# A change to a kernel

A Trainium2 kernel in Tile. Each change is traced through the code before it is run; then its result is given, and at the end why.

## The inputs

From the reference program:

~~~python
D_MODEL = 1024
BATCH = 1
SEQ = 4096
DEPTH = 1
ATTN_HEADS = 8
ATTN_KV_HEADS = 2
ATTN_HEAD_DIM = 64
Q_PER_KV = ATTN_HEADS // ATTN_KV_HEADS
WINDOW = 128
ATTN_BLOCK = WINDOW
ATTN_WIDTH = ATTN_HEADS * ATTN_HEAD_DIM
KV_WIDTH = ATTN_KV_HEADS * ATTN_HEAD_DIM
HGRN_HEADS = 4
HGRN_KEY_DIM = 128
HGRN_VAL_DIM = 128
HGRN_WIDTH = HGRN_HEADS * HGRN_VAL_DIM
HGRN_KEY_WIDTH = HGRN_HEADS * HGRN_KEY_DIM
HGRN_CHUNK = 32
MIX_WIDTH = ATTN_WIDTH + HGRN_WIDTH
IN_SPLITS = [ATTN_WIDTH, KV_WIDTH, KV_WIDTH, HGRN_KEY_WIDTH, HGRN_KEY_WIDTH, HGRN_WIDTH, HGRN_WIDTH]
IN_WIDTH = sum(IN_SPLITS)
N_GROUPS = 4
EXPERTS_PER_GROUP = 8
N_EXPERTS = N_GROUPS * EXPERTS_PER_GROUP
TOP_K = 2
EXPERT_FF = D_MODEL // 4
NORM_EPS = 1e-6
NEG_INF = -1e30
kernel_name = "hymba_swa_sink_hgrn2_hmoe_layer"
_drawn_inputs = setup_inputs
def setup_inputs(seed: int = 0) -> dict:
    key = jax.random.key(seed)
    ks = jax.random.split(key, 24)
    f32 = jnp.float32
    L, D = DEPTH, D_MODEL
    def nrm(k, shape, scale):
        return jax.random.normal(k, shape, f32) * scale
    return {
        "x": nrm(ks[0], (BATCH, SEQ, D), 1.0),
        "c": nrm(ks[1], (BATCH, D), 1.0),
        "ln1_pre": 1.0 + nrm(ks[2], (L, D), 0.02),
        "ln1_post": 1.0 + nrm(ks[3], (L, D), 0.02),
        "ln2_pre": 1.0 + nrm(ks[4], (L, D), 0.02),
        "ln2_post": 1.0 + nrm(ks[5], (L, D), 0.02),
        "w_ada": nrm(ks[6], (L, D, 6 * D), 0.25 * D ** -0.5),
        "b_ada": nrm(ks[7], (L, 6 * D), 0.01),
        "w_in": nrm(ks[8], (L, D, IN_WIDTH), D ** -0.5),
        "attn_sinks": nrm(ks[9], (L, ATTN_HEADS), 0.5),
        "attn_out_norm": 1.0 + nrm(ks[10], (L, ATTN_WIDTH), 0.02),
        "hgrn_lb": nrm(ks[11], (L + 1, HGRN_KEY_WIDTH), 0.1),
        "hgrn_out_norm": 1.0 + nrm(ks[12], (L, HGRN_WIDTH), 0.02),
        "w_out": nrm(ks[13], (L, MIX_WIDTH, D), MIX_WIDTH ** -0.5),
        "w_router_group": nrm(ks[14], (L, D, N_GROUPS), D ** -0.5),
        "b_router_group": nrm(ks[15], (L, N_GROUPS), 0.01),
        "w_router_expert": nrm(ks[16], (L, D, N_EXPERTS), D ** -0.5),
        "b_router_expert": nrm(ks[17], (L, N_EXPERTS), 0.01),
        "w_exp_gate": nrm(ks[18], (L, N_EXPERTS, D, EXPERT_FF), D ** -0.5),
        "w_exp_up": nrm(ks[19], (L, N_EXPERTS, D, EXPERT_FF), D ** -0.5),
        "w_exp_down": nrm(ks[20], (L, N_EXPERTS, EXPERT_FF, D), EXPERT_FF ** -0.5),
    }
def setup_inputs(seed=0):
    import zlib
    import numpy as np
    out = dict(_drawn_inputs(seed))
    spreads = {}
    factors = {'ln1_pre': 4.386,
     'ln1_post': 5.681,
     'ln2_post': 29.891,
     'attn_sinks': 26.608,
     'attn_out_norm': 5.927,
     'hgrn_lb': 8.0,
     'hgrn_out_norm': 7.603,
     'b_router_group': 8.0,
     'b_router_expert': 5.51}
    for name, (base, spread) in spreads.items():
        noise = np.random.default_rng([zlib.crc32(name.encode()), seed]).standard_normal(out[name].shape)
        drawn = base * np.exp(spread * noise) if base else spread * noise
        out[name] = __import__('jax').numpy.asarray(drawn.astype(out[name].dtype))
    for name, factor in factors.items():
        out[name] = (out[name] * factor).astype(out[name].dtype)
    return out
~~~

## The kernel

This version passes the check below. Parts that the changes do not touch are left out, as marked.

~~~python
import math
from contextlib import ExitStack
import concourse.bass as bass
import concourse.tile as tile
from concourse import mybir
from concourse.masks import make_identity
from concourse._compat import with_exitstack
F32 = mybir.dt.float32
F16 = mybir.dt.float16
FR = mybir.dt.float32r
BF = mybir.dt.bfloat16
I32 = mybir.dt.int32
# ... lines 13 to 17 left out
PSUM = bass.MemoryType.PSUM
DRAM = bass.MemoryType.DRAM
P = 128
D = 1024
# ... lines 22 to 24 left out
class Clock:
    DMA = 360.0
    LAG = {"PE": 110.0, "Activation": 150.0, "DVE": 127.0, "Pool": 100.0, "dma": 150.0}
    def __init__(self):
        self.at, self.wr, self.use, self.slot, self.count, self.last, self.tags = {}, {}, {}, {}, {}, {}, {}
# ... lines 30 to 54 left out
    def place(self, t):
# ... lines 56 to 60 left out
        self.last[slot] = t.name
        self.wr[t.name] = []
    def note(self, ins):
        eng, op = str(ins.engine).split(".")[-1], str(ins.opcode)
        rd = [s for s in map(self.span, ins.ins) if s]
# ... lines 66 to 133 left out
WAIT = "wait"
# ... lines 135 to 137 left out
    def add(self, line, first=False):
        self.live.insert(0 if first else len(self.live), [line, self.clock.at.get("PE", 0.0), False, ()])
# ... lines 140 to 158 left out
    def run(self, line=None):
# ... lines 160 to 174 left out
class Ring:
# ... lines 176 to 186 left out
    def take(self):
        return (yield from take([self]))[1]
    def drop(self, *tiles):
        self.gone.update(t.tensor.name for t in tiles)
def take(rings):
    while True:
        R = next((R for R in rings if R.free()), None)
        if R is None:
            yield WAIT
            continue
        yield [R.next()[1]]
        if R.free():
            pool, name, bufs = R.next()
            t = pool.tile(R.shape, R.dt, name=name, bufs=bufs)
            R.out.append(t.tensor.name)
            R.clock.place(t.tensor)
            return R, t
# ... lines 204 to 207 left out
    def tile(self, shape, dt):
        n = 1
        for d in shape[1:]:
            n *= d
        words = -(-n * SIZE.get(dt, 4) // 4)
        self.used += words
        t = self.flat[:shape[0], self.used - words:self.used].bitcast(dt)
        dims = "abcd"[:len(shape) - 1]
        return t.rearrange("p (%s) -> p %s" % (" ".join(dims), " ".join(dims)), **dict(zip(dims[1:], shape[2:])))
class Layer:
    def __init__(self, tc, a, T):
        self.caps = self.CAPS
        self.clock = Clock()
        self.tc, self.nc, self.a, self.T = tc, self.clock.wrap(tc.nc), a, T
# ... lines 222 to 229 left out
    def no_dep(self, ins, kind, reason):
        for j in self.issued.get(kind, []):
            self.tc.declare_no_dep(ins.ins, j.ins, reason=reason)
    def copy(self, dst, src, scale=None):
        at, n = self.clock.at, src.free_size()
        if at.get("Activation", 0.0) + n / 1.2 + 50 <= at.get("DVE", 0.0) + n / 0.96 + 66:
            return self.nc.scalar.activation(dst, src, AF.Copy, scale=1.0 if scale is None else scale)
        if scale is None:
            return self.nc.vector.tensor_copy(dst, src)
        return self.nc.vector.tensor_scalar_mul(dst, src, scale)
    def mul(self, dst, a, b, late):
        at, n = self.clock.at, dst.free_size()
        late = late or at.get("Pool", 0.0) + 2.15 * n > at.get("DVE", 0.0) + n / 0.96 + 1500
        (self.nc.vector if late else self.nc.gpsimd).tensor_tensor(dst, a, b, op=ALU.mult)
    def scatter(self, dst, idx, src, kind, reason, **kw):
        self.nc.gpsimd.memset(self.spacer, 0.0)
        i = self.nc.gpsimd.indirect_dma_start(
            out=dst, out_offset=bass.IndirectOffsetOnAxis(ap=idx, axis=0), in_=src, in_offset=None, **kw)
        self.no_dep(i, kind, reason)
        self.issued.setdefault(kind, []).append(i)
        return i
    def gather(self, dst, src, idx, **kw):
        return self.nc.gpsimd.indirect_dma_start(
            out=dst, out_offset=None, in_=src, in_offset=bass.IndirectOffsetOnAxis(ap=idx, axis=0), **kw)
    def rstd(self, pool, ss, n, width, name, bufs=None, also=None):
        nc, m = self.nc, ss.shape[0]
        v = pool.tile([P, n], F32, name=name + "v", bufs=bufs)[:m]
        if also is None:
# ... lines 258 to 263 left out
    def setup(self, ctx):
        tc, nc = self.tc, self.nc
        self.dram = ctx.enter_context(tc.tile_pool(name="dram", bufs=1, space=DRAM))
        NT, T = self.NT, self.T
        d = self.dram
        self.hg_d = [d.tile([P, 512], F32, name=f"hg_d{i}") for i in range(NT)]
# ... lines 270 to 278 stand in the diff
        self.ident = cst.tile([P, P], F32, name="ident")
        make_identity(nc, self.ident)
        self.mhalf = cst.tile([P, 4], F32, name="mhalf")
        nc.vector.memset(self.mhalf, -0.5)
        self.cum = cst.tile([P, 36], BF, name="cum")
        self.eord = cst.tile([P, 32], I32, name="eord")
        self.place = cst.tile([P, 2, 32], F32, name="place")
        self.pm = cst.tile([32, 32], F32, name="pm")
        self.cap = cst.tile([P, 32], BF, name="cap")
        self.trows = cst.tile([P, 1], I32, name="trows")
        self.spacer = cst.tile([1, 1], F32, name="spacer")
    def pools(self, ctx):
# ... lines 291 to 294 left out
        cst = ctx.enter_context(tc.tile_pool(name="b_c", bufs=1))
# ... lines 296 to 300 left out
        self.nc.scalar.activation(dst_hi, src, AF.Copy, scale=scale)
        self.nc.vector.scalar_tensor_tensor(dst_lo, src, scale, dst_hi, op0=ALU.mult, op1=ALU.subtract)
    def pow2floor(self, t):
        ti = t.bitcast(I32)
        self.nc.vector.tensor_scalar(ti, ti, 0x7F800000, None, op0=ALU.bitwise_and)
    def start(self, ip, w16h, load_x, h_sum, h_norm, h_flip, h_split, consts):
        nc, a, it, sw, isw, bA, bB, bnd = self.nc, self.a, self.it, self.sw, self.isw, self.bA, self.bB, self.bnd
        ps_j, ps_t, ps_s, ps_o = self.ps
        H, NW = 256, 4
# ... lines 310 to 312 left out
        nc.scalar.dma_start(bt[:, 0], a["b_ada"][0, 0:D].rearrange("(k p) -> p k", p=P))
        nc.scalar.dma_start(bt[:, 1], a["b_ada"][0, D:2 * D].rearrange("(k p) -> p k", p=P))
        nc.scalar.dma_start(bt[:, 2], a["ln1_pre"][0].rearrange("(k p) -> p k", p=P))
        wav = a["w_ada"][0].rearrange("(p k) n -> p k n", k=KC)
        order = "aawawxawawawawaww"
        was, wss, done, rows = [], [], {"a": 0, "w": 0}, []
        queue = list(order)
# ... lines 320 to 335 left out
                    wss.append(ip.tile([P, 2048], F32, name="ws", bufs=NW))
# ... lines 337 to 354 left out
        def ada(c):
            if c % 2 == 0:
                rows.append((ps_s, ps_j)[c // 4].tile([1, 2, H], F32, name=("ps_s", "ps_j")[c // 4]))
# ... lines 358 to 449 left out
    def g_side(self, mp, pool, w16a):
# ... lines 451 to 454 left out
        H = 256
# ... lines 456 to 538 left out
    def out_scales(self, mp, load, loaded, no):
# ... lines 540 to 557 left out
        rows = am[:, :KC * n].rearrange("p (k i) -> p k i", i=n)
# ... lines 559 to 587 left out
    def sweep1(self, w16a):
        tc, nc, a, T = self.tc, self.nc, self.a, self.T
        NB = 2 * P
        NBLK = T // NB
        with ExitStack() as ctx:
            ent = ctx.enter_context
            cst = ent(tc.tile_pool(name="m_cst", bufs=1))
# ... lines 595 to 644 left out
            def h_sum(b):
# ... lines 646 to 648 left out
                for t in range(2):
                    junk = (hT[:, 2 * t:2 * t + 2].rearrange("p k u n -> p (k u n)") if b else
# ... lines 651 to 655 left out
            def h_flip(b, kk):
                pt = st["pt", b, kk] = ps_t.tile([P, 2, NB], F32, name="ps_t")
# ... lines 658 to 667 left out
                    nc.vector.tensor_scalar(hf[:, k2], st["pt", b, kk][:, k2], bA[:, k:k + 1], bB[:, k:k + 1],
                                            op0=ALU.mult, op1=ALU.add)
# ... lines 670 to 838 left out
                    Sn = hg.tile([P, 4, P], F32, name="S", bufs=2)
# ... lines 840 to 867 left out
            with tc.tile_pool(name="i_p", bufs=1) as ip:
# ... lines 869 to 873 left out
            S0 = hg.tile([P, 4, P], F32, name="S", bufs=2)
# ... lines 875 to 963 left out
    def g_wo(self):
# ... lines 965 to 976 left out
        for k in range(KC):
            ws = staged[k]
# ... lines 979 to 985 left out
    def sweep2(self, w16a):
        tc, nc, a, T, NT = self.tc, self.nc, self.a, self.T, self.NT
        NB = 2 * P
        NBLK = T // NB
        RB = 4
        batch = [RB * i for i in range(NT // RB)] + [NT - 2, NT]
        c16, st = self.c16, self.st2
        with ExitStack() as ctx:
            ent = ctx.enter_context
            cst = ent(tc.tile_pool(name="n_cst", bufs=1, reuse_waits="tile"))
# ... lines 996 to 1006 left out
            down, idi = const([P, 8], F32, "down"), const([P, NT], I32, "idi")
# ... lines 1008 to 1016 left out
            for i, t in ((1, A2), (2, B2), (0, G1)):
                nc.sync.dma_start(t, self.mod_d[i].to_broadcast([P, D]))
            nc.sync.dma_start(br[:, 0:4], self.bcast(a["b_router_group"], 4))
            nc.sync.dma_start(br[:, 4:36], self.bcast(a["b_router_expert"], 32))
            def g_const():
                jp = op.tile([P, P], I32, name="xr")
# ... lines 1023 to 1027 left out
                nc.gpsimd.iota(down, pattern=[[-1, 8]], base=8, channel_multiplier=0,
# ... lines 1029 to 1052 left out
                nc.scalar.activation(wr16[:, :, 0], wr, AF.Copy, scale=rs[:, 6:7])
                yield
                nc.vector.scalar_tensor_tensor(wr16[:, :, 1], wr, rs[:, 6:7], wr16[:, :, 0],
                                               op0=ALU.mult, op1=ALU.subtract)
# ... lines 1057 to 1067 stand in the diff
                for r in range(32):
                    nc.gpsimd.memset(self.cap[:, r:r + 1], float(self.caps[r]))
                st["fill"] = True
            def g_attn(n):
# ... lines 1072 to 1075 left out
                mix = op.tile([P, D], F32, name="mix")
# ... lines 1077 to 1128 left out
                def tr(g, kb):
# ... lines 1130 to 1132 left out
                    pt = ps_t.tile([P, 4, P], F32, name="ps_t")
# ... lines 1134 to 1174 left out
                for kk in (1, 0):
# ... lines 1176 to 1180 left out
                    pt = ps_t.tile([P, 4, P], F32, name="ps_t")
# ... lines 1182 to 1208 left out
            def g_post(n):
# ... lines 1210 to 1227 left out
                if late:
                    junk = op.tile([P, D], F32, name="mix")
                else:
                    hT = at.tile([P, 2, KC, P], F16, name="h2T", bufs=2)
                    junk = hT[:, 0].rearrange("p k n -> p (k n)")
# ... lines 1233 to 1245 left out
                def half(kk):
                    yield [h2, "ps_t"]
                    pt = ps_t.tile([P, 4, P], F32, name="ps_t")
# ... lines 1249 to 1254 left out
                if late:
                    other = half(1)
# ... lines 1257 to 1283 left out
                pl = ps_s.tile([P, 2, 36], F32, name="ps_s")
# ... lines 1285 to 1293 left out
            def g_route(m):
# ... lines 1295 to 1297 left out
                n0, B = batch[m], batch[m + 1] - batch[m]
                def tile(shape, dt, name, bufs=1):
                    return st["end", m].tile(shape, dt) if end else rt.tile(shape, dt, name=name, bufs=bufs)
# ... lines 1301 to 1304 left out
                def first(dst, s, v, vmax, n, fi):
# ... lines 1306 to 1319 left out
                gm = tile([P, 6, RB], F32, "gm")[:, :, :B]
                sf = tile([P, 3, RB], F32, "sf")[:, :, :B]
# ... lines 1322 to 1326 left out
                g1 = tile([P, RB, 4], F32, "g1")[:, :B]
                yield from first(g1, sf[:, 2], l4, gm[:, 0], 4, fi)
                nc.scalar.activation(ge, ge, AF.Exp)
                yield
                et = big[:, 0, :B].rearrange("p b (e g) -> p b e g", g=4)
                nc.vector.tensor_tensor(et, lg[:, :, 4:36].rearrange("p b (g e) -> p b e g", g=4),
                                        g1[:, :, None, :].to_broadcast([P, B, 8, 4]), op=ALU.mult)
                yield
                nc.vector.tensor_reduce(es, et, axis=AX.X, op=ALU.add)
                nc.vector.tensor_reduce(gm[:, 1], ge, axis=AX.X, op=ALU.add)
                for c in range(2):
                    yield
                    nc.vector.tensor_reduce(gm[:, 2 + c], es, axis=AX.X, op=ALU.max)
                    if c == 0:
                        nc.vector.reciprocal(gm[:, 1], gm[:, 1])
                    yield
                    yield from first(o8[:, c], sf[:, c], es, gm[:, 2 + c], 8, fi)
# ... lines 1344 to 1347 left out
                oh = (st["lgs", m].rearrange("p b e -> p (b e)").bitcast(BF)[:, :64 * RB]
                      .rearrange("p (c b e) -> p c b e", c=2, e=32)[:, :, :B])
                for c in range(2):
                    nc.vector.tensor_tensor(oh[:, c].rearrange("p b (g e) -> p b g e", g=4),
                                            g1.rearrange("p b (g o) -> p b g o", o=1).to_broadcast([P, B, 4, 8]),
                                            o8[:, c][:, :, None, :].to_broadcast([P, B, 4, 8]), op=ALU.mult)
                mm = tile([P, RB, 36], BF, "mm")[:, :B]
# ... lines 1355 to 1360 left out
                pr = ps_s.tile([P, RB, 36], F32, name="ps_s")[:, :B]
                nc.tensor.matmul(pr, before, mm, start=True, stop=False)
                nc.tensor.matmul(pr, ones, cum[:, None, :].to_broadcast([P, B, 36]), start=False, stop=B == 1)
                for j in range(B - 1):
# ... lines 1365 to 1371 stand in the diff
                    nc.vector.tensor_reduce(cs, mm.rearrange("p b e -> p e b"), axis=AX.X, op=ALU.add)
                nc.scalar.activation(gm[:, 3], gm[:, 3], AF.Exp)
                for c in range(2):
                    nc.vector.scalar_tensor_tensor(sf[:, c], sf[:, 2], 8.0, sf[:, c], op0=ALU.mult, op1=ALU.add)
                nc.vector.tensor_scalar(sf[:, 2], sf[:, 2], -float(T), float(4 * T), op0=ALU.mult, op1=ALU.add)
                nc.vector.tensor_scalar(sf[:, 0:2], sf[:, 0:2], -float(T), float(40 * T), op0=ALU.mult, op1=ALU.add)
                ev = big[:, :, :B]
# ... lines 1379 to 1383 left out
                for c in range(2):
                    nc.vector.tensor_reduce(gm[:, 4 * c], ev[:, c], axis=AX.X, op=ALU.add)
                nc.vector.tensor_reduce(gm[:, 5], g1, axis=AX.X, op=ALU.add)
                yield
# ... lines 1388 to 1393 stand in the diff
                nc.vector.tensor_scalar_add(gm[:, 4], gm[:, 3], 1.0)
                yield
                nc.vector.reciprocal(gm[:, 4], gm[:, 4])
                yield
                nc.vector.tensor_mul(pl[:, :, 0, 2], gm[:, 1], gm[:, 4])
                yield
                nc.vector.tensor_mul(pl[:, :, 1, 2], pl[:, :, 0, 2], gm[:, 3])
                nc.vector.tensor_add(cum, cum, cs)
                if m == max(0, NT // RB - 2):
# ... lines 1403 to 1406 left out
                for b in range(B):
                    for c in range(2):
                        self.scatter(self.tab_d, sl[:, c, b:b + 1], pl[:, b, c], "tab", "other rows of the table")
                        yield rest
                    self.scatter(self.list_d, sl[:, 2, b:b + 1], idi[:, n0 + b:n0 + b + 1], "list",
                                 "other rows of the list")
# ... lines 1413 to 1417 left out
            def g_order():
# ... lines 1419 to 1422 left out
                ei, ef = cut(32, 2, I32), cut(32, 2)
# ... lines 1424 to 1429 left out
                pi, pj, pt = cut(P, 1, I32), cut(P, 1), cut(P, 1)
# ... lines 1431 to 1442 left out
                same, gl = cut(32, 32), cut(32, 4)
# ... lines 1444 to 1505 left out
            w = rt.tile([P, 2, RB, 32], F32, name="big").rearrange("p c b e -> p (c b e)")[:32, :P]
            nc.vector.tensor_copy(w, counts().to_broadcast([32, P]))
            pv = ps_s.tile([P, 32], F32, name="ps_s")
            nc.tensor.matmul(pv, w, self.pm, start=True, stop=True)
            nc.vector.tensor_copy(self.place[:, 1], pv)
    CAPS = (384,384,384, 368, 352, 352, 320, 272, 384, 352, 336, 304, 304, 288, 256, 256,
            352, 304, 304, 288, 272, 256, 256, 256, 320, 288, 256, 256, 256, 256, 256, 256)
    def order(self, cp, rp, rps):
        nc, T, NT = self.nc, self.T, self.NT
        cnt = self.place[:, 1]
        one = rp.tile([P, 32], F32, name="one")
        nc.vector.memset(one, 1.0)
        ov = rp.tile([P, 32], F32, name="ov")
        nc.vector.tensor_sub(ov, cnt, self.cap)
        nc.vector.tensor_scalar(ov, ov, 0.0, 127.0, op0=ALU.max, op1=ALU.add)
        oi = rp.tile([P, 32], I32, name="oi")
# ... lines 1522 to 1524 left out
        oc = self.oc = rp.tile([P, 33], F32, name="oc")
        nc.vector.memset(oc[:, 0:1], 0.0)
        nc.vector.tensor_tensor_scan(oc[:, 1:33], one, ov, 0.0, ALU.mult, ALU.add)
        self.nover = cp.tile([P, 1], I32, name="nover")
        nc.vector.tensor_copy(self.nover, oc[:, 32:33])
        gsz = rp.tile([P, 4], F32, name="gsz")
        nc.vector.tensor_reduce(gsz, cnt.rearrange("p (g e) -> p g e", e=8), axis=AX.X, op=ALU.add)
        gbase = self.gbase = cp.tile([P, 5], F32, name="gbase")
# ... lines 1533 to 1543 stand in the diff
        yield
        self.yrow = cp.tile([P, P], I32, name="yrow")
        nc.vector.tensor_tensor(self.yrow.rearrange("p (g n) -> p g n", g=4),
                                pt[:, 1].rearrange("p (g n) -> p g n", g=4),
                                gbase[:, 0:4].rearrange("p (g o) -> p g o", o=1).to_broadcast([P, 4, 32]),
# ... lines 1549 to 1556 stand in the diff
        nc.gpsimd.iota(pi, pattern=[[0, 1]], base=0, channel_multiplier=1)
        pidx = rp.tile([P, 1], F32, name="pidx")
        nc.vector.tensor_copy(pidx, pi)
        gt = rp.tile([P, 33], F32, name="gt")
        nc.vector.tensor_scalar(gt, oc, pidx, None, op0=ALU.is_gt)
        oh = rp.tile([P, 32], F32, name="oh")
        nc.vector.tensor_sub(oh, gt[:, 1:33], gt[:, 0:32])
        st = rp.tile([P, 32], F32, name="st")
        nc.vector.tensor_scalar(st, oc[:, 0:32], pidx, -128.0, op0=ALU.subtract, op1=ALU.mult)
        nc.vector.tensor_add(st, st, self.cap)
        nc.vector.scalar_tensor_tensor(st, eid, float(T), st, op0=ALU.mult, op1=ALU.add)
        o2 = rp.tile([P, 3, 32], F32, name="o2")
        nc.vector.tensor_mul(o2[:, 0], oh, eid)
        nc.vector.tensor_mul(o2[:, 1], oh, st)
        nc.vector.tensor_tensor(o2[:, 2].rearrange("p (g e) -> p g e", g=4),
                                oh.rearrange("p (g e) -> p g e", g=4),
                                self.gbase[:, 0:4].rearrange("p (g o) -> p g o", o=1).to_broadcast([P, 4, 8]),
                                op=ALU.mult)
        o2s = rp.tile([P, 3], F32, name="o2s")
# ... lines 1576 to 1578 left out
    def list_rows(self, cp, rp):
        nc, T, NT = self.nc, self.T, self.NT
        gbase = self.gbase
        q = rp.tile([P, NT], F32, name="q")
# ... lines 1583 to 1585 left out
        gid = rp.tile([P, 4], F32, name="gid")
        gi = rp.tile([P, 4], I32, name="gi")
        nc.vector.tensor_scalar(gi, self.eord.rearrange("p (g e) -> p g e", e=8)[:, :, 0], 3, None,
                                op0=ALU.logical_shift_right)
        yield
        nc.vector.tensor_copy(gid, gi)
# ... lines 1592 to 1607 stand in the diff
        yield
        row = rp.tile([P, NT], F32, name="row")
        nc.vector.tensor_scalar(row, q, gid[:, 0:1], None, op0=ALU.add)
        step = rp.tile([P, 3], F32, name="step")
        nc.vector.tensor_sub(step, gid[:, 1:4], gid[:, 0:3])
        for i in range(3):
            t = rp.tile([P, NT], F32, name="tq")
            nc.vector.tensor_scalar(t, q, gbase[:, i + 1:i + 2], step[:, i:i + 1], op0=ALU.is_ge, op1=ALU.mult)
# ... lines 1616 to 1618 left out
        self.lrow = cp.tile([P, NT], I32, name="lrow")
        nc.vector.tensor_copy(self.lrow, row)
    def experts(self):
        tc, nc, a, T, NT = self.tc, self.nc, self.a, self.T, self.NT
        caps = self.caps
        CM = max(P, *caps)
        wv = [a[k][0].rearrange("e (p k) f -> (e p) (k f)", p=P) for k in ("w_exp_gate", "w_exp_up")]
        wv.append(a["w_exp_down"][0].rearrange("e (p k) f -> (e p) (k f)", p=P))
        with ExitStack() as ctx:
            ent = ctx.enter_context
            ws_p = ent(tc.tile_pool(name="e_ws", bufs=1, reuse_waits="tile"))
            cp = ent(tc.tile_pool(name="e_c", bufs=1, reuse_waits="tile"))
            wp = ent(tc.tile_pool(name="e_w", bufs=1, reuse_waits="tile"))
            xg_p = ent(tc.tile_pool(name="e_xg", bufs=1, reuse_waits="tile"))
            xT_p = ent(tc.tile_pool(name="e_xT", bufs=1, reuse_waits="tile"))
            ap_ = ent(tc.tile_pool(name="e_a", bufs=2, reuse_waits="tile"))
            yp = ent(tc.tile_pool(name="e_y", bufs=1, reuse_waits="tile"))
            fp = ent(tc.tile_pool(name="e_f", bufs=1, reuse_waits="tile"))
            ps_g = ent(tc.tile_pool(name="ps_g", bufs=4, space=PSUM, reuse_waits="tile"))
            ps_x = ent(tc.tile_pool(name="ps_x", bufs=2, space=PSUM, reuse_waits="tile"))
            ps_d = ent(tc.tile_pool(name="ps_d", bufs=2, space=PSUM, reuse_waits="tile"))
            WS = Ring(self.clock, ws_p, [P, 2048], F32, "ws", 3, [(fp, "ws3", 1)])
            W = Ring(self.clock, wp, [P, 2048], FR, "w", 8)
            XG = Ring(self.clock, xg_p, [P, D], F32, "xg", 4)
            YY = Ring(self.clock, fp, [P, 2 * D], F32, "yy", 2)
            XT = Ring(self.clock, xT_p, [P, 2, CM], FR, "xT", 13)
            Y = Ring(self.clock, yp, [P, D], F32, "y", 3)
# ... lines 1646 to 1662 left out
            def x_chunk(xc, xg, k, C):
                yield ["ps_x"]
                px = ps_x.tile([P, CM], F32, name="ps_x")
# ... lines 1666 to 1670 left out
            def gate_up(xT, w, C, r=None, end=(), last=False):
                ps = []
                for i in range(2):
                    pg = ps_g.tile([P, CM], F32, name="ps_g")[:, :C]
                    for k in range(KC):
                        if r is not None and i == 0:
# ... lines 1677 to 1683 left out
                        if last and i:
                            XT.drop(xT[k])
                        yield 0
                    W.drop(*end[i:i + 1])
                    ps.append(pg)
                    if i == 0:
                        th = self.th = ap_.tile([P, CM], F32, name="th")[:, :C]
# ... lines 1691 to 1697 stand in the diff
                    for f in range(2):
                        yield [avs[f]]
                        for n, (u, v) in enumerate(((0, 0), (1, 0), (0, 1))):
                            nc.tensor.matmul(pd, avs[f][:, u, j * P:j * P + m], wd[f][:, v, c * 512:(c + 1) * 512],
                                             start=(f == 0 and n == 0), stop=(f == 1 and n == 2))
# ... lines 1703 to 1708 stand in the diff
                i = self.scatter(self.y_d, rows, y[:m], "y", "rows of other pairs",
                                 bounds_check=2 * T - 1, oob_is_err=False)
                self.issued.setdefault(kind, []).append(i)
                self.no_dep(i, "yr", "rows of earlier groups")
            def put_out(y, rows):
                self.scatter(a["out"][0], rows, y, "out", "rows of other tokens", compute_op=ALU.add,
                             bounds_check=T - 1, oob_is_err=False)
            def run(g):
                while True:
# ... lines 1718 to 1721 left out
            def load_w(r, i, e):
                t = yield from WS.take()
                nc.sync.dma_start(t, wv[i].rearrange("(e p) n -> e p n", p=P)[bass.ds(e, 1)]
                                  .rearrange("e p n -> (e p) n"))
                st["ws", r, i] = t
            tile_n = [-(-c // P) for c in caps]
            def load_x(r, j, x):
                m = min(P, caps[r] - j * P)
                self.gather(x[:m], self.h2_d, self.tokid[:m, 4 * r + j:4 * r + j + 1])
# ... lines 1731 to 1739 left out
            rp = ent(tc.tile_pool(name="r_p", bufs=1, reuse_waits="tile"))
            steps = self.order(cp, rp, ps_x)
            next(steps)
            n_over = nc.values_load(self.nover[0:1, 0:1], min_val=0, max_val=P)
            with tc.For_i(0, n_over, 1) as it:
                pidx = self.over(rp)
                of = fp.tile([P, 3], F32, name="of")
                nc.sync.dma_start(of, self.over_d[bass.ds(it, 1), :].to_broadcast([P, 3]))
                oi = fp.tile([P, 4], I32, name="oi")
# ... lines 1749 to 1755 stand in the diff
                x = run(XG.take())
                self.gather(x, self.h2_d, oi[:, 3:4])
                xT, avs = [], []
                wl = [run(W.take()) for _ in range(4)]
                ws = [run(YY.take()) for i in range(2)]
                for i in range(2):
                    self.gather(ws[i], wv[i], oi[:, 0:1])
                for k in range(KC):
                    xT.append(run(XT.take()))
                    run(x_chunk(xT[k], [x], k, P))
                def split(t, i, f):
                    v, part = pieces(t, ws[i % 2], i, f)
# ... lines 1768 to 1771 left out
                for f in range(2):
                    run(gate_up(xT, [split(wl[2 * f + i], i, f) for i in range(2)], P))
                    avs.append(act(*self.gu, P))
                self.gather(ws[0], wv[2], oi[:, 0:1])
                y = run(Y.take())
                run(down(avs, [split(wl[f], 2, f) for f in range(2)], 0, P, y, pf[:, 2:3]))
                nc.gpsimd.indirect_dma_start(
                    out=self.y_d, out_offset=bass.IndirectOffsetOnAxis(ap=oi[:, 2:3], axis=0), in_=y,
                    in_offset=None, bounds_check=2 * T - 1, oob_is_err=False)
                for ring in (W, XG, XT, Y, YY):
# ... lines 1782 to 1784 left out
            for j in range(tile_n[0]):
                load_x(0, j, run(XG.take()))
            run(steps)
            eord = cp.tile([P, 32], I32, name="eord")
            nc.gpsimd.tensor_copy(eord, self.eord)
            G2 = cp.tile([P, D], F32, name="G2")
            nc.scalar.dma_start(G2, self.mod_d[3].to_broadcast([P, D]))
# ... lines 1792 to 1802 left out
            def g_hi():
                for r, i, f in places:
                    while ("ws", r, i) not in st:
                        yield WAIT
                    ws = st["ws", r, i]
# ... lines 1808 to 1814 left out
            def g_lo():
                for n in range(2 * len(places)):
                    while len(lows) <= n:
                        yield WAIT
                    r, i, f, ws, w, t, p, end = lows[n]
# ... lines 1820 to 1825 left out
            def g_x():
                yield 8000.0
                for r in range(1, 32):
                    for j in range(tile_n[r]):
                        x = yield from XG.take()
# ... lines 1831 to 1833 left out
            def g_xT():
                for r in range(32):
                    while ("xg", r, tile_n[r] - 1) not in st:
                        yield WAIT
                    xg = [st["xg", r, j] for j in range(tile_n[r])]
                    yield xg
                    for k in range(KC):
                        xc = yield from XT.take()
                        yield from x_chunk(xc, xg, k, caps[r])
                        st["xT", r, k] = xc
                    XG.drop(*xg)
            def g_main():
                for r in range(32):
                    C = caps[r]
                    avs = []
                    for f in range(2):
# ... lines 1850 to 1856 left out
                        avs.append(act(*self.gu, C))
                    we.add(g_down(r, avs))
            def g_down(r, avs):
                C = caps[r]
                while ("w", r, 2, 1) not in st:
                    yield WAIT
                wd = [st["w", r, 2, f] for f in range(2)]
                yield [v[1] for v in wd] + [avs[0]]
                for j in range(tile_n[r]):
# ... lines 1866 to 1886 stand in the diff
                nc.scalar.activation(junk, y, AF.Square, accum_out=ss)
                yield
                r = self.rstd(fp, ss, 1, D, name, 4)
# ... lines 1890 to 1899 stand in the diff
                yield from self.list_rows(cp, fp)
                yield
                y = yield from Y.take()
                nc.vector.memset(y, 0.0)
# ... lines 1904 to 1915 stand in the diff
                    st["ti", m] = True
                    yield 3000.0
            def g_fin(m):
                g, i = divmod(m, NT // 4)
                while ("ti", m) not in st or st.get(("left", g), 1):
                    yield WAIT
                if not i:
# ... lines 1923 to 1931 stand in the diff
                for h in range(g + 1, 4):
                    self.no_dep(rd, "y%d" % h, "rows of later groups")
                self.issued.setdefault("yr", []).append(rd)
                yield [yy, "DVE"]
                y0, y1 = yv[:, :D], yv[:, D:]
                nc.vector.tensor_tensor(y0, y0, y1, op=ALU.add)
                yield [yy, "Activation"]
                yield from norm(y0, y1, "rf")
                put_out(y0, ti[:, m:m + 1])
                R.drop(yy)
# ... lines 1942 to 1952 stand in the diff
                        yield WAIT
                    for m in range(g * NT // 4, (g + 1) * NT // 4):
                        we.add(g_fin(m))
                        if g < 3:
                            yield 6000.0
            we = Weave(self.clock)
            for line in (g_load(), g_x(), g_hi(), g_lo(), g_xT(), g_list(), g_other(), g_ends()):
                we.add(line)
            we.run(g_main())
            we.finish()
@with_exitstack
def kernel_body(ctx, tc, *args):
    a = dict(zip(_INS + ["out"], args))
    T = a["x"].shape[1]
    ctx.enter_context(tc.manual_schedule())
    L = Layer(tc, a, T)
    L.setup(ctx)
    with tc.tile_pool(name="wa", bufs=1) as wpa:
        w16a = wpa.tile([P, KC, 2, 768], F16, name="w16a")
        with ExitStack() as both:
            L.pools(both)
# ... lines 1974 to 1980 left out
def kernel(**inputs):
# ... lines 1982 to 1988 left out
    for name in _INS:
        a = _np.ascontiguousarray(inputs[name])
        arrays[f"in_{name}_dram"] = a
        args.append(nc.dram_tensor(f"in_{name}_dram", a.shape, _mybir.dt.from_np(a.dtype), kind="ExternalInput").ap())
    for i, (shape, dtype) in enumerate(_OUTS):
        dt = _mybir.dt.from_np(_np.dtype(dtype))
        args.append(nc.dram_tensor(f"out_{i}_dram", shape, dt, kind="ExternalOutput").ap())
# ... lines 1996 to 1999 left out
~~~

## The check

Each version is built for the chip and then run in the instruction-level simulator with its race detector on. The run must end, and the outputs must be finite and agree with the reference within bounds. A version can fail by a data race, a semaphore race, a deadlock, NaN or inf, wrong values, a read of memory that it has not written, or a refusal by the build. The simulator fills memory that was never written with NaN and refuses most reads of bytes that still belong to an earlier tile. Tile gives a tile its slot at its first write; tiles of one tag take their slots in the order in which the code first writes them, while other ready work may be reordered; a deadlock over slots is found when the kernel is built.

## Change 1, to the kernel above

~~~diff
--- before.py
+++ after.py
@@ -270,9 +270,10 @@
         self.hT_d = [d.tile([P, KC, 2, 2 * P], F16, name=f"hT_d{i}") for i in range(NT // 2)]
         self.mod_d = [d.tile([1, D], F32, name=f"mod_d{i}") for i in range(4)]
         self.h2_d = d.tile([T, D], F32, name="h2_d")
-        self.tab_d = d.tile([32 * T, 3], F32, name="tab_d")
+        self.tab_d = d.tile([32 * T, 4], F32, name="tab_d")
         self.list_d = d.tile([4 * T, 1], I32, name="list_d")
         self.y_d = d.tile([2 * T, D], F32, name="y_d")
+        self.y30_d = d.tile([self.caps[30], D], F32, name="y30_d")
         self.over_d = d.tile([P, 3], F32, name="over_d")
         self.issued = {}
         cst = self.cst = ctx.enter_context(tc.tile_pool(name="cst", bufs=1))
@@ -1057,11 +1058,10 @@
                 st["const"] = True
                 yield ["Pool"]
                 fill = op.tile([P, D], F32, name="xr")
-                nc.gpsimd.memset(fill, float(16 * T))
+                nc.gpsimd.memset(fill, float(40 * T))
                 v = self.tab_d.rearrange("(p n) o -> p (n o)", p=P)
-                for c in range(0, 96 * T // P, D):
-                    n = min(96 * T // P - c, D)
-                    nc.sync.dma_start(v[:, c:c + n], fill[:, :n])
+                for c in range(0, 128 * T // P, D):
+                    nc.sync.dma_start(v[:, c:c + D], fill)
                 filli = op.tile([P, T // 32], I32, name="xr")
                 nc.gpsimd.memset(filli, 0)
                 nc.sync.dma_start(self.list_d.rearrange("(p n) o -> p (n o)", p=P), filli)
@@ -1365,7 +1365,7 @@
                     nc.tensor.matmul(pr[:, j + 1:], ones, mm[:, j:j + 1].to_broadcast([P, B - 1 - j, 36]),
                                      start=False, stop=j == B - 2)
                 nc.vector.tensor_sub(gm[:, 3], gm[:, 3], gm[:, 2])
-                pl = tile([P, RB, 2, 3], F32, "pl2", 2)[:, :B]
+                pl = tile([P, RB, 2, 4], F32, "pl2", 2)[:, :B]
                 nc.vector.tensor_copy(pl[:, :, :, 0], bc(idi[:, n0:n0 + B], 2))
                 cs = tile([P, 36], BF, "cs")
                 with nc.allow_low_precision("small integers"):
@@ -1388,6 +1388,7 @@
                 sl = tile([P, 3, RB], I32, "sl", 2)[:, :, :B]
                 for c in range(2):
                     nc.vector.tensor_tensor(sl[:, c], sf[:, c], gm[:, 4 * c], op=ALU.add)
+                    nc.vector.tensor_tensor(pl[:, :, 1 - c, 3], sf[:, c], gm[:, 4 * c], op=ALU.add)
                 nc.vector.tensor_tensor(sl[:, 2], sf[:, 2], gm[:, 5], op=ALU.add)
                 for c in range(2):
                     nc.vector.tensor_scalar(pl[:, :, c, 1], gm[:, 5], 2.0, float(c), op0=ALU.mult, op1=ALU.add)
@@ -1533,11 +1534,11 @@
         nc.vector.memset(gbase[:, 0:1], 0.0)
         nc.vector.tensor_tensor_scan(gbase[:, 1:5], one[:, 0:4], gsz, 0.0, ALU.mult, ALU.add)
         yield
-        trow = rp.tile([P, P, 3], F32, name="trow")
+        trow = rp.tile([P, P, 4], F32, name="trow")
         self.gather(trow.rearrange("p c o -> p (c o)"), self.tab_d.rearrange("(r c) o -> r (c o)", c=P), self.trows)
         yield
-        pt = rps.tile([P, 3, P], F32, name="ps_x")
-        for o in range(3):
+        pt = rps.tile([P, 4, P], F32, name="ps_x")
+        for o in range(4):
             nc.tensor.transpose(pt[:, o], trow[:, :, o], self.ident)
         self.tokid = cp.tile([P, P], I32, name="tok")
         nc.vector.tensor_scalar_min(self.tokid, pt[:, 0], float(T - 1))
@@ -1549,8 +1550,10 @@
                                 op=ALU.add)
         self.wgt = cp.tile([P, P], F32, name="wgt")
         nc.vector.tensor_copy(self.wgt, pt[:, 2])
-        self.last = cp.tile([P, 2, 4], I32, name="last")
-        nc.vector.tensor_copy(self.last, pt[:, 0:2, P - 4:])
+        self.last = cp.tile([P, 2, 8], I32, name="last")
+        nc.vector.tensor_copy(self.last, pt[:, 0:2, P - 8:])
+        self.mate = cp.tile([P, 8], F32, name="mate")
+        nc.vector.tensor_copy(self.mate, pt[:, 3, P - 8:])
     def over(self, rp):
         nc, T, oc, eid = self.nc, self.T, self.oc, self.place[:, 0]
         pi = rp.tile([P, 1], I32, name="pi")
@@ -1592,16 +1595,36 @@
         yield
         out = self.last[:, 1]
         nc.vector.tensor_scalar(out, out, 1, None, op0=ALU.logical_shift_right)
-        other = cp.tile([P, 4], I32, name="other")
-        nc.vector.tensor_scalar(other, self.yrow[:, P - 4:], 1, None, op0=ALU.bitwise_xor)
-        yield
-        of = rp.tile([P, 2, 4], F32, name="of4")
+        other = cp.tile([P, 8], I32, name="other")
+        nc.vector.tensor_scalar(other, self.yrow[:, P - 8:], 1, None, op0=ALU.bitwise_xor)
+        yield
+        of = rp.tile([P, 3, 8], F32, name="of4")
         nc.vector.tensor_copy(of[:, 0], out)
         nc.vector.tensor_copy(of[:, 1], other)
-        yield
-        nc.vector.scalar_tensor_tensor(out, gid[:, 3:4].to_broadcast([P, 4]), float(T), of[:, 0],
+        nc.vector.tensor_copy(of[:, 2], self.last[:, 0])
+        both, in_ = rp.tile([P, 2, 4], F32, name="both"), rp.tile([P, 2, 4], F32, name="in")
+        for i in range(2):
+            nc.vector.scalar_tensor_tensor(both[:, i], self.place[:, 0, 31 - i:32 - i].to_broadcast([P, 4]), -float(T),
+                                           self.mate[:, 4 * i:4 * i + 4], op0=ALU.mult, op1=ALU.add)
+        yield
+        nc.vector.tensor_scalar(in_, both, 0.0, None, op0=ALU.is_ge)
+        nc.vector.scalar_tensor_tensor(out, gid[:, 3:4].to_broadcast([P, 8]), float(T), of[:, 0],
                                        op0=ALU.mult, op1=ALU.add)
-        nc.vector.tensor_scalar_min(other, of[:, 1], float(2 * T - 1))
+        nc.vector.tensor_scalar_min(of[:, 1], of[:, 1], float(2 * T - 1))
+        near = rp.tile([P, 4], F32, name="near")
+        nc.vector.tensor_scalar_add(near, both[:, 1], float(-T))
+        yield
+        for i in range(2):
+            nc.vector.scalar_tensor_tensor(both[:, i], both[:, i], float(self.caps[31 - i]), in_[:, i],
+                                           op0=ALU.is_lt, op1=ALU.mult)
+        yield
+        nc.vector.scalar_tensor_tensor(self.last[:, 0, 0:4], both[:, 0], float(T), of[:, 2, 0:4],
+                                       op0=ALU.mult, op1=ALU.add)
+        nc.vector.tensor_mul(near, near, both[:, 1])
+        yield
+        nc.vector.tensor_copy(other, of[:, 1])
+        self.near = cp.tile([P, 4], I32, name="near")
+        nc.vector.tensor_scalar_add(self.near, near, float(T))
         self.other = other
         yield
         nc.vector.scalar_tensor_tensor(gid, gid, float(T), gbase[:, 0:4], op0=ALU.mult, op1=ALU.subtract)
@@ -1691,7 +1714,7 @@
                         nc.scalar.activation(th, pg, AF.Tanh, scale=0.5)
                         nc.vector.scalar_tensor_tensor(th, th, 1.0, pg, op0=ALU.add, op1=ALU.mult)
                 self.gu = ps
-            def down(avs, wd, j, m, y, wgt, other=None):
+            def down(avs, wd, j, m, y, wgt, other=None, total=None):
                 for c in range(2):
                     yield ["ps_d"]
                     pd = ps_d.tile([P, 512], F32, name="ps_d")[:m]
@@ -1703,6 +1726,9 @@
                     v = slice(c * 512, c * 512 + 512)
                     if other is None:
                         self.copy(y[:m, v], pd, wgt)
+                        if total is not None:
+                            nc.vector.scalar_tensor_tensor(total[:m, v], pd, wgt, total[:m, v],
+                                                           op0=ALU.mult, op1=ALU.add)
                     else:
                         nc.vector.scalar_tensor_tensor(y[:m, v], pd, wgt, other[:m, v], op0=ALU.mult, op1=ALU.add)
             def put_y(y, rows, m, kind):
@@ -1749,7 +1775,7 @@
                 nc.vector.scalar_tensor_tensor(oi[:, 0:1], of[:, 0:1], 128.0, pidx, op0=ALU.mult, op1=ALU.add)
                 nc.vector.tensor_add(oi[:, 1:2], of[:, 1:2], pidx)
                 nc.vector.tensor_scalar_min(oi[:, 1:2], oi[:, 1:2], float(32 * T - 1))
-                pf = fp.tile([P, 3], F32, name="pf")
+                pf = fp.tile([P, 4], F32, name="pf")
                 self.gather(pf, self.tab_d, oi[:, 1:2])
                 nc.vector.tensor_add(oi[:, 2:3], pf[:, 1:2], of[:, 2:3])
                 nc.vector.tensor_scalar_min(oi[:, 3:4], pf[:, 0:1], float(T - 1))
@@ -1866,21 +1892,32 @@
                     m = min(P, C - j * P)
                     y = yield from Y.take()
                     wgt = self.wgt[:m, 4 * r + j:4 * r + j + 1]
-                    if r < 31:
+                    if r < 30:
                         yield from down(avs, [v[0] for v in wd], j, m, y, wgt)
                         we.add(g_put(y, r, j, m))
                         continue
-                    while ("other", j) not in st:
+                    while ("other", r, j) not in st:
                         yield WAIT
-                    o = st["other", j]
+                    o = st["other", r, j]
+                    if r == 30:
+                        yield from down(avs, [v[0] for v in wd], j, m, y, wgt, None, o)
+                        we.add(g_put(y, r, j, m))
+                        junk = yield from XT.take()
+                        we.add(g_last(o, junk.rearrange("p u c -> p (u c)").bitcast(BF)[:, :D], r, j, m))
+                        continue
                     yield from down(avs, [v[0] for v in wd], j, m, y, wgt, o)
-                    we.add(g_last(y, o, j, m), first=True)
+                    we.add(g_last(y, o, r, j, m), first=True)
                 W.drop(*(v[1] for v in wd))
             def g_put(y, r, j, m):
                 yield [y]
-                put_y(y, self.yrow[:m, 4 * r + j:4 * r + j + 1], m, "y%d" % (r // 8))
+                g = 4 if r == 30 else r // 8
+                if r == 30:
+                    nc.sync.dma_start(self.y30_d[j * P:j * P + m, :], y[:m])
+                else:
+                    put_y(y, self.yrow[:m, 4 * r + j:4 * r + j + 1], m, "y%d" % g)
                 Y.drop(y)
-                st["left", r // 8] = st.get(("left", r // 8), sum(tile_n[r // 8 * 8:min(r // 8 * 8 + 8, 31)])) - 1
+                n = tile_n[30] if r == 30 else sum(tile_n[8 * g:min(8 * g + 8, 30)])
+                st["left", g] = st.get(("left", g), n) - 1
             def norm(y, junk, name):
                 m = y.shape[0]
                 ss = fp.tile([P, 1], F32, name="s" + name, bufs=4)[:m]
@@ -1890,10 +1927,13 @@
                 yield [r, "DVE"]
                 nc.vector.scalar_tensor_tensor(y, y, r, G2[:m], op0=ALU.mult, op1=ALU.mult)
                 yield
-            def g_last(y, o, j, m):
+            def g_last(y, o, r, j, m):
                 yield [y]
                 yield from norm(y[:m], o[:m], "rl")
+                j += 4 * (r - 30)
                 put_out(y[:m], self.last[:m, 0, j:j + 1])
+                if r == 30:
+                    XG.drop(y)
             ti = cp.tile([P, NT], I32, name="ti")
             def g_list():
                 yield 12000.0
@@ -1904,12 +1944,13 @@
                 none = fp.tile([P, 1], I32, name="none")
                 nc.vector.memset(none, T)
                 yield
-                for j in range(tile_n[31]):
-                    m = min(P, caps[31] - j * P)
-                    put_y(y, self.yrow[:m, P - 4 + j:P - 3 + j], m, "y3")
-                    self.scatter(self.list_d, self.last[:m, 1, j:j + 1], none[:m], "none", "other rows of the list",
-                                 bounds_check=4 * T - 1, oob_is_err=False)
-                    yield 3000.0
+                for r in (30, 31):
+                    for j in range(tile_n[r]):
+                        m, i = min(P, caps[r] - j * P), 4 * (r - 30) + j
+                        put_y(y, self.yrow[:m, P - 8 + i:P - 7 + i], m, "y3")
+                        self.scatter(self.list_d, self.last[:m, 1, i:i + 1], none[:m], "none%d" % r,
+                                     "other rows of the list", bounds_check=4 * T - 1, oob_is_err=False)
+                        yield 3000.0
                 Y.drop(y)
                 for m in range(NT):
                     self.gather(ti[:, m:m + 1], self.list_d, self.lrow[:, m:m + 1])
@@ -1923,9 +1964,11 @@
                     yield 5000.0
                 rings = [YY]
                 if g == 3:
-                    while ("other", tile_n[31] - 1) not in st:
+                    while ("ws", 31, 2) not in st:
                         yield WAIT
-                    rings += [WS, W]
+                    rings += [WS]
+                    if ("w", 31, 2, 1) in st:
+                        rings += [W]
                 R, yy = yield from take(rings)
                 yv = yy.bitcast(F32)
                 rd = nc.sync.dma_start(yv, self.y_d[2 * P * m:2 * P * (m + 1), :].rearrange("(t c) d -> t (c d)", c=2))
@@ -1942,11 +1985,17 @@
             def g_other():
                 while st.get(("left", 3), 1):
                     yield WAIT
-                for j in range(tile_n[31]):
-                    m = min(P, caps[31] - j * P)
-                    o = yield from XG.take()
-                    self.gather(o[:m], self.y_d, self.other[:m, j:j + 1])
-                    st["other", j] = o
+                for r in (30, 31):
+                    for j in range(tile_n[r]):
+                        m, i = min(P, caps[r] - j * P), 4 * (r - 30) + j
+                        o = yield from XG.take()
+                        while r == 31 and st.get(("left", 4), 1):
+                            yield WAIT
+                        self.gather(o[:m], self.y_d, self.other[:m, i:i + 1])
+                        if r == 31:
+                            self.gather(o[:m], self.y30_d, self.near[:m, j:j + 1],
+                                        bounds_check=caps[30] - 1, oob_is_err=False)
+                        st["other", r, j] = o
             def g_ends():
                 for g in range(4):
                     while ("left", g) not in st:
~~~

### Trace

1. Hunks in order.
- `setup`: `tab_d` becomes [32T,4]; new DRAM tile `y30_d` [caps[30], D] = [256,1024].
- `g_const`: fill value 40T; fill loop over 128T/P columns.
- `g_route`: `pl` gets a fourth column, written at `pl[:, :, 1 - c, 3]`.
- `order`: `trow` [P,P,4], `pt` [P,4,P] in tag `ps_x`; `last` [P,2,8]; new `mate` [P,8].
- `list_rows`: `other`, `of` widened; new `both`, `in_`, `near`, `self.near`.
- `down`: new `total` accumulation from `pd`.
- overflow loop: `pf` [P,4].
- `g_down`, `g_put`, `g_last`: expert 30 takes a new path, an extra `XT.take()`, a plain DMA to `y30_d`, counter `("left", 4)`.
- `g_list`, `g_fin`, `g_other`: loops over r = 30, 31; new ring choice; new gather from `y30_d`.

2. Fill. 128·4096/128 = 4096 columns, trips c = 0, 1024, 2048, 3072, each [128,1024]; `v` has 32T·4/128 = 4096 columns. All of `tab_d` is written. Empty rows hold 163840: `tokid` clamps to 4095, `yrow` and `last` exceed their `bounds_check`.

3. Shapes. `pt` is 4·128·4 = 2048 bytes, one bank; each transpose writes 128 fp32 columns. `pl[:, :, 1 - c, 3]` is [P,B], matching `sf[:, c]`; c = 0, 1 fill both choices before the scatters. `caps[30] = caps[31] = 256`, so `tile_n` is 2 each. `junk` is [P,2,384] of 4 bytes = 1536 bf16, enough for `[:, :D]`. SBUF growth is about 1 KiB; the total cannot be formed.

4. What `mate` holds. `sf[:, c]` is 40T − T·(8·sg + se). With `down` descending from 8 and `sf[:, 2]` mapped as 4T − T·sg, sg = 4 − g and se = 8 − e give T·(8g + e), so the row is T·expert id + position. `mate` is the partner's table row; columns 0:4 belong to rank 30, 4:8 to rank 31.

5. `both`. i = 0 uses `place[:, 0, 31:32]`, the id of rank 31 (`eid` in `over`), against `mate[:, 0:4]`; i = 1 uses rank 30 against `mate[:, 4:8]`. The flag is 0 ≤ position < 256. Empty rows give 40T − id·T ≥ 9T, flag 0. `near` = (pos − T)·flag + T: pos, or T, which is beyond `caps[30] - 1` and skipped. `near` reads `both[:, 1]` before the flags overwrite it, in DVE program order.

6. Token cases. A token in rank 30 and an earlier expert: `o` gathers the partner row `yrow ^ 1`, `total` adds `pd·wgt`, `g_last` norms and adds to `out`. A token in 30 and 31, both within capacity: `last[:, 0, 0:4]` gains T, so rank 30's `put_out` skips it; rank 31 gathers a zero row from `y_d`, then `y30_d[near]` overwrites it. A token in rank 30 whose rank-31 half overflowed: flag 0, partner row written by the overflow loop and not zeroed, since `g_list` zeroes only rows of table entries within capacity. The values are consistent.

7. Does `("left", 3)` still reach zero? n = sum(tile_n[24:30]) = 3+3+2+2+2+2 = 14, and ranks 24..29 call `g_put` 14 times. `("left", 4)` starts from 2 and falls twice; before the first put, `st.get(..., 1)` holds `g_other` back. Both counters close.

8. `y30_d` coverage. j = 0 writes rows 0:128, j = 1 rows 128:256. The gather is traced after both, and no `no_dep` is declared on it, so Tile's read-after-write edge on the DRAM tile applies. The two gathers into `o[:m]` write one SBUF tile and get a write-after-write edge. Ordered.

9. XG ring, 4 slots. `g_other` takes four tiles: (30,0), (30,1), (31,0), (31,1). It starts after `("left", 3)` is 0, so after rank 29's down. Could `g_x` still need slots for rank 31? `g_xT` runs ahead of `g_main` by at most 13 XT tiles against 8 per rank; rank 30's gate_up drops its tiles in the last pass, so rank 31's transposes finish without any `other` tile if its x tiles are already taken. If `g_x` had not taken them, `g_other` holding (30,*), (31,0) leaves one slot; `g_last` drops the rank-30 tiles after `g_down(30)`, which needs only `avs` and `("other", 30, j)`. No cycle remains there.

10. The extra `XT.take()` in `g_down(30)`, never dropped. `take` allocates in ring order and needs the oldest tile gone. 256 takes plus the overflow loop's precede or interleave. If all eight rank-31 tiles are out, the next slot is 13 back, a rank-30 tile, already dropped: junk 1 and junk 2 get rank-30 slots (five are available). If junk is taken amid rank 31's tiles, at most 8 + 2 = 10 ≤ 13 tiles are live. Is first-write order kept? Junk is allocated at `take` and first written later in `norm`, while `g_xT` may take and write a later tile; slots are given at first write, and 10 live of 13 leaves room either way. `junk` is an FR tile written as bf16 by ScalarE in SBUF, then never read.

11. `total` in `down`. `self.copy(y[:m, v], pd, wgt)` may run on ScalarE while the DVE `scalar_tensor_tensor` reads the same `pd` bank. The Trainium skill, PSUM page, states that two engines reading one bank and quadrant collide, reads against reads included. Tile serialises same-bank pairs of two engines within a tensor, and both accesses are to the one tile `pd`. The instruction has one PSUM tensor input, `total` in place in SBUF, `wgt` as a pointer scalar: legal. This closes on Tile's tracker.

12. `"none%d" % r` scatters. Within one rank rows differ and `no_dep` applies; across ranks a token in both hits the same `list_d` row, and the separate kinds keep the dependency. `put_y(..., "y3")` zero rows are distinct per (token, choice). The `ti` gathers follow with normal edges.

13. Do the `y_d` gathers race with writes? `g_other` follows all `"y3"` puts of ranks 24..29; rank 30 no longer writes `y_d`. Whether the zero puts of `g_list` precede is settled by timing, 12000 ns against rank 29's end, and in trace order they come far earlier.

14. `g_fin` with g = 3. It waits for `("ws", 31, 2)`, the last WS load, so WS has no further taker in `g_load`; W joins only after the last `("w", 31, 2, 1)`. `rings` is fixed once, and YY and WS alone free up as `R.drop(yy)` runs. A WS slot frees after its split; those lines are left out. Tokens marked `none` have `ti` = T, skipped by `put_out`; their `y_d` rows are zero or partner rows, finite. Y ring: rank 31's `y` is not dropped, but they are the last two takes of 3 slots, after rank 30's are dropped in `g_put`.

15. Weighing. No step reached a certain fault. The riskiest new access is the second read of `pd` beside a ScalarE copy, closed by both reading the single tile `pd = ps_d.tile(...)`; next come the undropped XT junk and four XG tiles, whose counts fit. The forecast is a pass, with a build refusal or slot deadlock as the residual risk.

Verdict before the run: it passes the check (chance of passing: 62 in 100).

### Result

The version passed the check. It also gave the right result on a Trainium2 chip.

## Why change 1 passed

A near version failed with a data race:

~~~text
RaceCondition: Single-core race (core 0)
WRITE(list_d_113) without proper synchronization with prior op WRITE(list_d_113) that updates DMASW2_49 to 240, but this WRITE only waited on DMASW2_49 >= 224. Both are SDMA packets (numbered per (queue, engine) ring, over the whole run, in the order their producers registered them): prior is packet #108 on SWDGE queue 0 (qPoolDynamic) engine 1; current is packet #114 on SWDGE queue 0 (qPoolDynamic) engine 0: different SDMA engines of one queue, and nothing but a waited semaphore orders packets across engines. Remedy: wait the earlier DMA's semaphore before issuing the later one, or keep every [cut]
[cut]
~~~

From that version to this one (the hunks that bear on the fault; 8 others are left out):

~~~diff
--- before.py
+++ after.py
@@ -1946,6 +1949,6 @@
                         m, i = min(P, caps[r] - j * P), 4 * (r - 30) + j
                         put_y(y, self.yrow[:m, P - 8 + i:P - 7 + i], m, "y3")
-                        self.scatter(self.list_d, self.last[:m, 1, i:i + 1], none[:m], "none",
-                                     "the same in rows of the list", bounds_check=4 * T - 1, oob_is_err=False)
+                        self.scatter(self.list_d, self.last[:m, 1, i:i + 1], none[:m], "none%d" % r,
+                                     "other rows of the list", bounds_check=4 * T - 1, oob_is_err=False)
                         yield 3000.0
                 Y.drop(y)
~~~

The weakest point is the pair of scatter groups into `list_d` in `g_list`. `scatter` calls `self.no_dep(i, kind, reason)` against every earlier scatter of the same kind, so a shared kind removes the write-after-write wait. A token routed to both rank 30 and rank 31 has one list position (`gm[:, 5]` in `pl[:, :, c, 1]`, halved by the shift), so both ranks write the same `list_d` row.

The near version issued both ranks under the kind `"none"`. Its message shows two writes to `list_d_113` from SWDGE queue 0, on engines 1 and 0, the later waiting for 224 where the earlier raises the semaphore to 240, one DMA's 16 short. The message gives no source lines; the pair is likely a rank-30 and a rank-31 scatter. The message states the deciding rule: only a waited semaphore orders packets across engines. The Trainium skill, DMA page, agrees.

Here `"none%d" % r` drops the wait only within a rank, where rows differ, and keeps it across ranks. The kernel before the change used one kind safely because it scattered rank 31 alone. Both writes carry the value T, so the near version would likely give the same bytes on a chip (not run).

The trace in hindsight. The forecast was right. Step 12 decided it: "the separate kinds keep the dependency". Step 15 ranked the second read of `pd` above it.

Step 5 holds: the id of a rank can be 31 at most, so "40T − id·T ≥ 9T" is right; it rests on `place[:, 0]` being the id, which `over` supports. Step 9 is false where it says that `g_down(30)` "needs only `avs` and `("other", 30, j)`": the printed code also waits for `("w", r, 2, 1)`, for `Y.take()` and, before it adds `g_last`, for `XT.take()`; step 10 counts that last take.

Step 4 guessed the form of `first`; steps 9, 10 and 14 rested on left-out `Ring` and load lines; step 13 leaned on timing. The pass settles the slot counts, the SBUF space and the `pd` reads for this input.

To carry over. When a loop of scatters issued under one `no_dep` kind is widened to a second expert rank, check whether one token can send both ranks to the same destination row. If so, giving the ranks separate kinds keeps the wait that orders those DMA writes.
